# A change to a kernel

A Trainium2 kernel in raw Bass. Each change is traced through the code before it is run; then its result is given, and at the end why.

## The inputs

From the reference program:

~~~python
D_MODEL = 1024
BATCH = 1
SEQ = 128
DEPTH = 2
DEC_BATCH = 1
DEC_SEQ = 512
PAST_LEN = 256
GRID_W = 64
N_HEADS = 8
KV_HEADS = 2
HEAD_DIM = 64
Q_GROUP = N_HEADS // KV_HEADS
WINDOW = 128
BLOCK = 128
ROPE_THETA = 10000.0
R_HEADS = 8
R_HEAD = 64
RW = R_HEADS * R_HEAD
LORA_W = 64
LORA_A = 64
LORA_G = 128
ATT_Q = N_HEADS * HEAD_DIM
ATT_KV = KV_HEADS * HEAD_DIM
D_IN = ATT_Q + 2 * ATT_KV + 3 * RW
MIX_W = ATT_Q + RW
D_FF = 2816
N_EXPERTS = 8
TOP_K = 2
D_FF_EXPERT = 1408
N_DENSE = (DEPTH + 1) // 2
N_MOE = DEPTH // 2
NORM_EPS = 1e-6
GN_EPS = 64e-5
NEG_INF = -1e30
kernel_name = 'hybrid_dit_rwkv7_swa_prefix_step'
_drawn_inputs = setup_inputs
def setup_inputs(seed: int = 0) -> dict:
    key = jax.random.key(seed)
    ks = iter(jax.random.split(key, 48))
    def nrm(shape, scale):
        return jax.random.normal(next(ks), shape, jnp.float32) * scale
    D = D_MODEL
    return {
        'x_prompt': nrm((BATCH, SEQ, D), 1.0),
        'x_sample': nrm((DEC_BATCH, DEC_SEQ, D), 1.0),
        'cache_k': nrm((DEC_BATCH, DEPTH, PAST_LEN, KV_HEADS, HEAD_DIM), 1.0),
        'cache_v': nrm((DEC_BATCH, DEPTH, PAST_LEN, KV_HEADS, HEAD_DIM), 1.0),
        'state_rwkv': nrm((DEC_BATCH, DEPTH, 2, R_HEADS, R_HEAD, R_HEAD), 0.5),
        'c': nrm((DEC_BATCH, D), 1.0),
        'c_ctx': nrm((D,), 1.0),
        'w_mod': nrm((DEPTH, D, 6 * D), 0.5 * D ** -0.5),
        'b_mod': nrm((DEPTH, 6 * D), 0.02),
        'g_pre_mix': 1.0 + nrm((DEPTH, D), 0.1),
        'g_post_mix': 1.0 + nrm((DEPTH, D), 0.1),
        'g_pre_ffn': 1.0 + nrm((DEPTH, D), 0.1),
        'g_post_ffn': 1.0 + nrm((DEPTH, D), 0.1),
        'w_in': nrm((DEPTH, D, D_IN), D ** -0.5),
        'mu_shift': 0.5 + nrm((DEPTH, 3 * RW), 0.1),
        'w_o': nrm((DEPTH, MIX_W, D), MIX_W ** -0.5),
        'attn_sink': nrm((DEPTH, N_HEADS), 0.5),
        'rw_w0': -0.5 + nrm((DEPTH, 2, RW), 0.5),
        'rw_w1': nrm((DEPTH, 2, D, LORA_W), D ** -0.5),
        'rw_w2': nrm((DEPTH, 2, LORA_W, RW), 0.1 * LORA_W ** -0.5),
        'rw_a0': nrm((DEPTH, 2, RW), 0.5),
        'rw_a1': nrm((DEPTH, 2, D, LORA_A), D ** -0.5),
        'rw_a2': nrm((DEPTH, 2, LORA_A, RW), 0.5 * LORA_A ** -0.5),
        'rw_g1': nrm((DEPTH, D, LORA_G), D ** -0.5),
        'rw_g2': nrm((DEPTH, LORA_G, RW), LORA_G ** -0.5),
        'rw_k_k': 0.85 + nrm((DEPTH, RW), 0.05),
        'rw_k_a': 1.0 + nrm((DEPTH, RW), 0.05),
        'rw_r_k': nrm((DEPTH, R_HEADS, R_HEAD), 0.1),
        'rw_ln_g': 1.0 + nrm((DEPTH, RW), 0.1),
        'rw_ln_b': nrm((DEPTH, RW), 0.02),
        'ffn_w1': nrm((N_DENSE, D, D_FF), D ** -0.5),
        'ffn_w3': nrm((N_DENSE, D, D_FF), D ** -0.5),
        'ffn_w2': nrm((N_DENSE, D_FF, D), D_FF ** -0.5),
        'moe_router': nrm((N_MOE, D, N_EXPERTS), D ** -0.5),
        'moe_w1': nrm((N_MOE, N_EXPERTS, D, D_FF_EXPERT), D ** -0.5),
        'moe_w3': nrm((N_MOE, N_EXPERTS, D, D_FF_EXPERT), D ** -0.5),
        'moe_w2': nrm((N_MOE, N_EXPERTS, D_FF_EXPERT, D), D_FF_EXPERT ** -0.5),
    }
def setup_inputs(seed=0):
    import zlib
    import numpy as np
    out = dict(_drawn_inputs(seed))
    spreads = {}
    factors = {'attn_sink': 28.2, 'rw_w1': 2.679, 'rw_w2': 3.21, 'rw_ln_b': 3.372}
    for name, (base, spread) in spreads.items():
        noise = np.random.default_rng([zlib.crc32(name.encode()), seed]).standard_normal(out[name].shape)
        drawn = base * np.exp(spread * noise) if base else spread * noise
        out[name] = __import__('jax').numpy.asarray(drawn.astype(out[name].dtype))
    for name, factor in factors.items():
        out[name] = (out[name] * factor).astype(out[name].dtype)
    return out
~~~

## The kernel

This version passes the check below. Parts that the changes do not touch are left out, as marked.

~~~python
from contextlib import ExitStack
import numpy as np
import concourse.bass as bass
from concourse import mybir
ALU = mybir.AluOpType
ACT = mybir.ActivationFunctionType
AX = mybir.AxisListType
F32 = mybir.dt.float32
F32R = mybir.dt.float32r
I32 = mybir.dt.int32
BF16 = mybir.dt.bfloat16
P = 128
D = 1024
KC = D // P
CTX = 128
LAT = 512
T = CTX + LAT
NT = T // P
DEPTH = 2
# ... lines 20 to 22 left out
NPAIR = RH // 2
# ... lines 24 to 33 left out
FT = DFF // P
FE = DFE // P
# ... lines 36 to 82 left out
def constants():
    c = np.zeros((P, NCON), np.float32)
    def put(name, a):
        at, w = CON[name]
# ... lines 87 to 106 left out
    tok = np.arange(LAT)
# ... lines 108 to 116 left out
    same = (s // HD == t // HD).astype(np.float32)
# ... lines 118 to 140 left out
class Signals:
    def __init__(self, name, sem):
        self.name, self.sem, self.count, self.last = name, sem, {}, None
    def sig(self, what):
        self.count[what] = self.count.get(what, 0) + 1
        self.last = (self.sem[what], self.count[what])
        return self.sem[what], 1
    def own_last_of(self, what):
        return self.sem[what], self.count[what]
# ... lines 150 to 153 left out
def build(nc, blocks, x_all, small, cond, sinkrows, router, low2, cache_k, cache_v, state, consts,
          y_all, new_k, new_v, new_state, h_rows, y_rows, h_plain):
    ctx = ExitStack()
    with ctx:
        def sb(name, shape, dt=F32):
            return ctx.enter_context(nc.sbuf_tensor(name, shape, dt))
# ... lines 160 to 165 left out
        w2 = sb("w2", [P, 3, 512])
# ... lines 167 to 174 left out
        hpar = sb("hpar", [P, 64])
# ... lines 176 to 184 left out
        ps = ctx.enter_context(nc.psum_tensor("ps", [P, 8, 512], F32))
        sem = {n: ctx.enter_context(nc.semaphore(n)) for n in SEMS}
        ring_sem = [ctx.enter_context(nc.semaphore(f"block_in{i}")) for i in range(RING)]
# ... lines 188 to 215 left out
        zlow = take(3 * T, c=3, t=T)
# ... lines 217 to 243 left out
        lw = take(T)
        cum = take(T)
        ka_m = cum.rearrange("p (i h t) -> p i h t", i=NT, h=2)
        kdt = take(T)
# ... lines 248 to 280 left out
        at = cursor[0]
# ... lines 282 to 412 left out
        msk = small2[:, 40:80].rearrange("p (i e) -> p i e", i=NT)
        nstat = small2[:, 80:100]
        pstat = small2[:, 200:220]
        phs = small2[:, 220:253].rearrange("p (b j) -> p b j", b=3)
        attst = small2[:, 110:190].rearrange("p (b a h) -> p b a h", b=4, a=5)
        rstat = small2[:, 150:200]
        def pair(n):
            return ps[:, 2 * n:2 * n + 2, :].rearrange("p b c -> p (b c)")
# ... lines 421 to 426 stand in the diff
            nc.tensor.matmul(dst, w_hi, m_hi, start=start, stop=False)
            nc.tensor.matmul(dst, w_hi, m_lo, start=False, stop=False)
            return nc.tensor.matmul(dst, w_lo, m_hi, start=False, stop=stop)
        def mm640_split(nc, n, w_hi, w_lo, h_hi, h_lo, start, stop):
            for h in range(2):
                sl = slice(320 * h, 320 * h + 320)
                mm = mm_split(nc, pair_r(n)[:, sl], w_hi, w_lo, h_hi[:, sl], h_lo[:, sl], start, stop)
            return mm
        def mm640(nc, n, lhsT, rhs, start, stop, rows=P):
            nc.tensor.matmul(pair(n)[0:rows, 384:512], lhsT, rhs[:, 0:CTX], start=start, stop=stop)
            return nc.tensor.matmul(pair(n)[0:rows, 512:1024], lhsT, rhs[:, CTX:T], start=start, stop=stop)
# ... lines 438 to 452 left out
        FIN = 2 * DEPTH - 1
# ... lines 454 to 464 left out
        def query_tiles(t):
            c = heads_of(t)
            return slice(c[0][0], c[-1][0] + 1)
# ... lines 468 to 471 left out
        def key_blocks(g, blkq):
            if blkq < 0:
                return ["ctx"]
# ... lines 475 to 510 left out
        def rows64(n):
            return slice(64 * n, 64 * n + 64)
# ... lines 513 to 516 left out
        def q_at(d, j):
            first, second, lat = scan_order(d)
# ... lines 519 to 626 left out
        def _(pe):
# ... lines 628 to 742 left out
            def scores(l, t):
# ... lines 744 to 751 left out
                tok = slice((blkq + 1) * P, (blkq + 2) * P)
# ... lines 753 to 764 left out
                two = slice(CTX + own[0] * P, CTX + (own[0] + 2) * P)
# ... lines 766 to 773 left out
                put(1, a1, kcT[rows64(1), :])
                put(0, a0, kcT[rows64(0), :])
                put(1, a1 + PAST, kT[rows64(1), two])
                put(0, a0 + PAST, kT[rows64(0), two])
# ... lines 778 to 796 left out
            def attend(l, t):
# ... lines 798 to 804 left out
                for k in range(len(heads) // 2):
                    for j in range(m):
                        for h in (2 * k, 2 * k + 1):
                            g = heads[h][1]
                            mm = nc.tensor.matmul(ps[rows64(g), 7, k * P:(k + 1) * P], value_op(g, key_blocks(g, blkq)[j]),
                                                  probT[:, t % 2, h * nk + j * P:h * nk + (j + 1) * P], start=j == 0, stop=j == m - 1)
                mm.then_inc(sem["at_o"], 1)
            def att_phase(l):
# ... lines 813 to 820 left out
                nc.tensor.transpose(ps[:, 6, PAST:PAST + P], kT[:, 0:CTX], ident)
                for i in range(NT):
                    mm = nc.tensor.transpose(pair640(3)[:, i * P:(i + 1) * P], vT[:, i * P:(i + 1) * P], ident)
                mm.then_inc(sem["kc_tr"], 1)
                for t in range(2, N_ATT + 4):
                    if t == N_ATT + 2:
                        turn_sums(2 * l, 1, kk_rows)
                    if t == N_ATT + 3:
                        pe.wait_ge(sem["tw_ev"], unit_at(l, 0) + 1)
                        low(unit_at(l, 0), 1, 2)
# ... lines 831 to 836 left out
                    if 3 <= t < N_ATT + 3:
                        turn_probs(l, t - 3, 1)
                    if t >= 4:
                        attend(l, t - 4)
                    if 3 <= t < N_ATT + 3:
                        turn_probs(l, t - 3, 2)
                    if t == N_ATT + 1:
                        pe.wait_ge(sem["at_exp"], l * N_ATT + N_ATT - 1)
# ... lines 845 to 853 stand in the diff
                    mm = nc.tensor.transpose(pair640(3)[:, i * P:(i + 1) * P], rkv[:, 8 + (n // 2) % NPAIR, i * P:(i + 1) * P], ident)
                mm.then_inc(sem["vt_tr"], 1)
            def keep_clock(bank, n):
                for _ in range(n):
                    nc.tensor.matmul(ps[:, bank, :], ident, C("cos"), start=True, stop=True)
            def spread(dst, src):
                for i in range(NT):
                    mm = nc.tensor.transpose(dst[:, i * P:(i + 1) * P], src[:, i * P:(i + 1) * P], ident)
                return mm
            def head_sums(n, dst, src, what):
                for c in range(NPAIR):
                    pe.wait_ge(sem[what], n // 2 * NPAIR + c + 1)
                    r = slice(32 * c, 32 * c + 32)
                    nc.tensor.matmul(pair(dst)[r, 384:512], C("head_sel32"), src[:, c, 0:CTX], start=True, stop=True)
                    mm = nc.tensor.matmul(pair(dst)[r, 512:1024], C("head_sel32"), src[:, c, CTX:T], start=True, stop=True)
                mm.then_inc(sem["sums_mm"], 1)
            def turn_sums(n, dst, src):
                pe.wait_ge(sem["sums_ev"], n + 1)
                for i in range(NT):
                    mm = nc.tensor.transpose(pair640(dst)[:, i * P:(i + 1) * P], src[:, i * P:(i + 1) * P], ident)
# ... lines 874 to 886 left out
            def kk_rows_of(l, c, dst):
                pe.wait_ge(sem["spread_ev"], 8 * l + c + 1)
                spread(pair640(dst), kk_spr[c]).then_inc(sem["kk_mm"], 1)
            def gram_back(a, b0, b1):
                for i in range(NT):
                    for b in range(2):
                        for h in range(2):
                            r = rows64(h)
                            mm = nc.tensor.matmul(ps[rows64(b), (b0, b1)[h], chunk(i)], ra[r, 1, 2 * i + b, :], b_dec[r, chunk(2 * i + b)], start=True, stop=True)
                mm.then_inc(sem["gr_mm"], 1)
            def gram(a, half, b0, b1, lhs):
                for n, i in enumerate(half_tiles(half)):
                    for b in range(2):
                        j = 2 * i + b
                        for h in range(2):
                            r = rows64(h)
                            mm = nc.tensor.matmul(ps[rows64(b), (b0, b1)[h], n * P:(n + 1) * P], lhs[r, chunk(j)],
                                                  ra[r, decay_slots(a), j, :], start=True, stop=True)
                mm.then_inc(sem["gr_mm"], 1)
            def through_w(b, half, b0, b1):
                for n, i in enumerate(half_tiles(half)):
                    for h in range(2):
                        for p in range(2):
                            r = rows64(p)
                            mm = nc.tensor.matmul(ps[rows64(h), (b0, b1)[p], n * P:(n + 1) * P], wu[r, i, h, 0, :],
                                                  bb[r, i, h, decay_slots(b), :].rearrange("p w t -> p (w t)"), start=True, stop=True)
                mm.then_inc(sem["mt_mm"], 1)
            def rwkv_first(l, it):
# ... lines 915 to 920 left out
                if b is not None:
                    pe.wait_ge(sem["lv1_ev"], LV1_UNIT * (b + 1))
                    pe.wait_ge(sem["mv_ev"], b + 1)
                    pe.wait_ge(sem["tk_ev"], 3 * (b + 1))
                    for i in range(NT):
                        for h in range(2):
                            for p in range(2):
                                r = rows64(p)
# ... lines 929 to 986 left out
                for i in range(NT):
                    for h in range(2):
                        for p in range(2):
                            r = rows64(p)
# ... lines 991 to 997 left out
            def level_product(i, at, b, lhs, rhs, swap):
                for q_to in range(2):
                    for q in range(2):
                        s = q ^ q_to if swap else q_to
                        to = q_to if swap else q
                        mm = nc.tensor.matmul(ps[rows64(to), 2 * b + s, at:at + CH], lhs[rows64(q), i, s, :], rhs[rows64(q), i, s, :], start=True, stop=True)
                return mm
            def level_block(a, level, b):
                tiles, swap = half_tiles(b), 2 <= level <= 5
                if level == 1 and b == 0:
                    pe.wait_ge(sem["gr_ev"], 5 * a + 3)
                    pe.wait_ge(sem["tk_ev"], 3 * a + 1)
                elif level == 1:
                    pe.wait_ge(sem["tk_ev"], 3 * a + 3)
# ... lines 1012 to 1017 left out
                if level <= 5:
                    for n, i in enumerate(tiles):
                        mm = level_product(i, CH * (len(tiles) + n), b, n_m, nt_m, swap)
                if level <= 4:
                    for n, i in enumerate(tiles):
                        mm = level_product(i, CH * n, b, nt_m, n_m, swap)
                if level >= 2:
# ... lines 1025 to 1028 left out
                    for n, i in enumerate(x_tiles(b)):
                        mm = level_product(i, CH * (2 * len(tiles) + n), b, s_m[level % 2] if swap else nt_m, xt, swap)
                mm.then_inc(sem["lv_mm"], 1)
            def scan_step(b, s):
                d = b % 2
                first, second, lat = scan_order(d)
# ... lines 1035 to 1042 left out
                j = lat[s - 1]
                for h in range(2):
                    r = rows64(h)
                    mm = nc.tensor.matmul(ps[r, 5, 0:CH], mt[r, j, :], q_at(d, j)[r, :], start=True, stop=True)
                if s == 1:
                    for h in range(2):
                        r = rows64(h)
                        mm = nc.tensor.matmul(ps[r, 5, CH:2 * CH], mt[r, second, :], q_at(d, second)[r, :], start=True, stop=True)
                mm.then_inc(sem["sc_mm"], 1)
            def rwkv_second(l, it):
                a, b, n = unit_at(l, it), unit_at(l, it - 1), unit_at(l, it + 1)
                for s in range(1, 13):
                    if a is not None:
                        level_block(a, (s + 1) // 2, (s + 1) % 2)
                    if b is not None and s <= SCAN:
                        if s == 1 and a is not None:
                            pe.wait_ge(sem["tk_ev"], 3 * a + 2)
# ... lines 1060 to 1078 stand in the diff
                    if a is not None and s == 4 and n is not None:
                        pe.wait_ge(sem["ta_ev"], n + 1)
                        pe.wait_ge(sem["vt_ev"], n // 2 + 1)
                    for k, (m, (blocks_at, row_at, turn_at)) in enumerate(zip(mod_groups(a), mod_slots(a))):
                        for q in range(4):
                            if blocks_at[q] == s:
                                mod_block(q, 6 + k)
                        if turn_at == s:
                            mod_turn(m, 6 + k)
                    if b is not None and s == 9:
                        pe.wait_ge(sem["sc_ev"], SCAN * (b + 1))
                        v, kr = vtk[:, (b // 2) % 2, :, :, :], kr_m[:, b % 2, :, :, :]
                        for i in range(NT):
                            for h in range(2):
                                for p in range(2):
                                    r = rows64(p)
                                    nc.tensor.matmul(ps[rows64(h), (4, 5)[p], chunk(i)], v[r, i, h, :], kr[r, i, h, :],
                                                     start=i == 0, stop=False, skip_group_check=True)
                        for i in range(NT):
                            for h in range(2):
                                for p in range(2):
                                    r = rows64(p)
                                    mm = nc.tensor.matmul(ps[rows64(h), (4, 5)[p], chunk(i)], wu[r, i, h, 1, :], bb[r, i, h, own_slot(b), :],
                                                          start=False, stop=False, skip_group_check=True)
                        mm.then_inc(sem["yu_mm"], 1)
                    if b is not None and s == 10:
                        pe.wait_ge(sem["yu_mm"], b + 1)
                        for i in range(NT):
                            for p in range(2):
                                for h in range(2):
                                    r = rows64(h)
# ... lines 1110 to 1120 left out
            def gn_mean(l, c, dst):
                mm640(nc, dst, C("head_mean"), oT[:, 4 + c, :], True, True).then_inc(sem["gn_mean_mm"], 1)
            def gn_bonus(l, c, dst):
                pe.wait_ge(sem["gn_sel"], l * NPAIR + c + 1)
                pe.wait_ge(sem["kr_prod"], l * NPAIR + c + 1)
                mm640(nc, dst, bon_sel[:, c, :], rkv[:, 4 + c, :], True, True).then_inc(sem["gn_bon_mm"], 1)
# ... lines 1127 to 1141 left out
            def wo_part(l, i, h, fc):
                half, tok = slice(h * 512, (h + 1) * 512), slice(i * P, (i + 1) * P)
                mm = mm_split(nc, pair(i % 2)[:, half], oT_hi[:, fc, tok], oT_lo[:, fc, tok], w_wo[:, fc, half],
# ... lines 1145 to 1154 left out
            def gn_gate(l, c):
# ... lines 1156 to 1159 left out
                mm640(nc, 2, w2[:, 2, c * P:(c + 1) * P], zlow[:, 2, :], True, True).then_inc(sem["gn_mm"], 1)
            def gn_norm(l, c):
# ... lines 1162 to 1166 left out
                spread(pair640(3), spr[:, c % 2, :]).then_inc(sem["gn_mm"], 1)
# ... lines 1168 to 1247 left out
            def ff_down(g, f0, f1):
                for h in range(2):
                    for j in range(f0 // 2, f1 // 2):
                        w_h, w_l = ffn_high(used[0]), first_split()
                        for f in (2 * j, 2 * j + 1):
                            half = slice(f % 2 * 512, (f % 2 + 1) * 512)
                            for i in range(NT):
# ... lines 1255 to 1260 left out
                                tok = slice(i * P, (i + 1) * P)
# ... lines 1262 to 1264 left out
            def ff_last(g, f0, f1):
                first, n = used[0], (f1 - f0) // 2
                held = [(ffn_high(first + d), ring_lo[:, (first + d) % RING, :]) for d in range(2 * n)]
                for i in range(NT):
                    tok = slice(i * P, (i + 1) * P)
                    def part(h, f):
# ... lines 1271 to 1306 left out
                nc.tensor.matmul(ps[:, 1, 0:NT * NE], C("before"), msk.rearrange("p i e -> p (i e)"), start=True, stop=False, skip_group_check=True)
# ... lines 1308 to 1465 left out
        def _(act):
# ... lines 1467 to 1492 left out
            def norm_out(k, kc):
# ... lines 1494 to 1498 left out
                A((hT_route if k == 3 else hT)[:, kc, to], pair(turn_pair(k, kc))[:, at], ACT.Identity, bias=mod[:, k // 2, sh + kc, g:g + 1],
                        scale=gpre[:, w, kc, g:g + 1]).then_inc(*E.sig("norm_ev_act"))
# ... lines 1501 to 1508 left out
            def proj_phase(l):
# ... lines 1510 to 1515 left out
                for o in range(PROJ_B):
# ... lines 1517 to 1520 left out
                    if o < 4:
                        A(qT[:, o, :], src, ACT.Copy, scale=HD ** -0.5).then_inc(*E.sig("proj_ev_act"))
# ... lines 1523 to 1526 left out
                    elif o < 18:
                        j = o - 6
                        pr = praw[:, j % 2, :]
                        if j < 2:
                            for z in (0, 129, 642):
                                A(pr[:, z:z + 1], C("ones")[:, 0:1], ACT.Copy, scale=0.0).then_inc(*E.sig("act_step"))
                        else:
                            act.wait_ge(sem["proj_ev_dve"], 13 * l + j - 1)
                        A(pr[:, 1:129], src[:, 0:CTX], ACT.Copy, scale=hpar[:, j:j + 1]).then_inc(*E.sig("act_step"))
                        A(pr[:, 130:642], src[:, CTX:T], ACT.Copy, scale=hpar[:, j:j + 1]).then_inc(*E.sig("proj_ev_act"))
                    elif o == 18:
                        A(zlow[:, 0, :], src, ACT.Tanh).then_inc(*E.sig("proj_ev_act"))
                    elif o == 19:
                        A(zlow[:, 1, :], src, ACT.Copy).then_inc(*E.sig("proj_ev_act"))
                    else:
                        A(zlow[:, 2, :], src, ACT.Tanh, scale=0.5).then_inc(*E.sig("proj_ev_act"))
# ... lines 1543 to 1550 left out
            def probs(l, t, h):
                nk = n_keys(query_block(t))
                last = h == len(heads_of(t)) - 1
                A(prob[:, t % 3, h * nk:(h + 1) * nk], score(t, h), ACT.Exp, bias=attst[:, t % 4, 0, h:h + 1],
                  accum_out=attst[:, t % 4, 2, h:h + 1]).then_inc(*E.sig("at_exp" if last else "act_step"))
            def att_phase(l):
                mod_row(MOD_ATT[l], 7)
                for t in range(N_ATT + 3):
                    u = t - 1
                    if 0 <= u < N_ATT:
# ... lines 1561 to 1563 left out
                        A(stat(u, 3), stat(u, 1), ACT.Exp).then_inc(*E.sig("act_step"))
# ... lines 1565 to 1573 left out
                    if t in KEY_SQUARE_AT:
                        c = KEY_SQUARE_AT[t]
                        A(oT[:, 4 + c, :], rkv[:, 4 + c, :], ACT.Square, scale=PR(l, "k_k", c)).then_inc(*E.sig("kk_prod"))
                    if t == N_ATT + 1:
                        rows_out(2 * l, 0, kk_rows)
                    if t == 1:
                        act.wait_ge(sem["kc_tr"], l + 1)
                        A(kcT[:, :], ps[:, 6, 0:PAST], ACT.Copy).then_inc(*E.sig("act_step"))
                        A(kctok[:, :], ps[:, 6, PAST:PAST + P], ACT.Copy).then_inc(*E.sig("act_step"))
                        A(vtok[:, :, :].rearrange("p i c -> p (i c)"), pair640(3), ACT.Copy).then_inc(*E.sig("kc_ev"))
            def rows_out(n, src, dst):
                act.wait_ge(sem["sums_mm"], n + 1)
                A(dst, pair640(src), ACT.Copy).then_inc(*E.sig("sums_ev"))
# ... lines 1587 to 1589 left out
            def rwkv_start(l):
# ... lines 1591 to 1593 left out
                spread(0, 0, kk_spr[0]).then_inc(*E.sig("spread_ev"))
                key_affine(n)
                values_ev(n)
                for k in range(3):
                    exps(n, k, None)
                mod_row(MOD_OPEN[l][0], 2)
                for c in range(1, NPAIR):
                    spread(0, c, kk_spr[c]).then_inc(*E.sig("spread_ev"))
# ... lines 1602 to 1611 stand in the diff
                A(lw[:, :], lw[:, :], ACT.Copy, bias=-HALF_DECAY, scale=-HALF_DECAY).then_inc(*E.sig("lw_ev"))
                act.wait_ge(sem["low_mm"], 2 * n + 2)
# ... lines 1614 to 1620 stand in the diff
                if n >= 1:
                    act.wait_ge(sem["tk_tr"], 3 * n)
                A(k_dec[:, :], kdt[:, :], ACT.Identity, bias=hpar[:, 36 + c:37 + c], scale=hpar[:, 32 + c:33 + c]).then_inc(*E.sig("kd_aff"))
            def values_ev(n):
                act.wait_ge(sem["vt_tr"], n // 2 + 1)
                A(vtk[:, (n // 2) % 2, :, :, :].rearrange("p i h t -> p (i h t)"), pair640(3), ACT.Copy).then_inc(*E.sig("vt_ev"))
            def exp_before(dst, scale):
                A(dst[:, :, 0:1], C("ones")[:, 0:NCH].unsqueeze(2), ACT.Copy).then_inc(*E.sig("act_step"))
                return A(dst[:, :, 1:CH], by_chunk(cum)[:, :, 0:CH - 1], ACT.Exp, scale=scale)
            def exps(n, k, b):
                d = n % 2
                if k == 0:
# ... lines 1633 to 1635 left out
                    ins = A(k_dec[:, :], cum[:, :], ACT.Exp, scale=-1.0) if d == 0 else exp_before(by_chunk(k_dec), 1.0)
                if k == 1:
                    ins = exp_before(ra[:, 1, :, :], 1.0) if d == 0 else A(ra[:, 1, :, :], by_chunk(cum), ACT.Exp, scale=-1.0)
# ... lines 1639 to 1644 left out
            def rwkv_first(l, it):
# ... lines 1646 to 1652 left out
                if b is not None:
# ... lines 1654 to 1659 left out
                    else:
                        act.wait_ge(sem["dec_ph"], b + 1)
                        A(qf[:, 1, :], st_in[:, c, d, :], ACT.Copy, scale=phs[:, b % 3, NCH:NCH + 1]).then_inc(*E.sig("qf_ev"))
# ... lines 1663 to 1666 left out
                if a is not None:
                    act.wait_ge(sem["tk_tr"], 3 * a + 1)
                    for s in range(2):
# ... lines 1670 to 1672 left out
                        ins.then_inc(*E.sig("tk_ev" if s else "act_step"))
                    for n, (dst, b0, b1) in enumerate(((btok, 4, 5), (ktok, 2, 3))):
                        act.wait_ge(sem["tk_tr"], 3 * a + 2 + n)
                        for s in range(2):
# ... lines 1677 to 1679 left out
                            ins.then_inc(*E.sig("tk_ev" if s else "act_step"))
                    act.wait_ge(sem["mv_mm"], a + 1)
                    for h in range(2):
                        ins = A(amv[:, :, h, 1, :], per_head(6, 7)[:, h, :, :], ACT.Copy)
                        ins.then_inc(*E.sig("mv_ev" if h else "act_step"))
            def rwkv_second(l, it):
                a, b, n = unit_at(l, it), unit_at(l, it - 1), unit_at(l, it + 1)
                for s in range(1, 13):
                    level, half = (s + 1) // 2, (s + 1) % 2
                    if a is not None and level <= 5:
# ... lines 1690 to 1694 left out
                        if level <= 4:
                            done = "n1_ev" if half else "lv0_ev" if level == 1 else "act_step"
# ... lines 1697 to 1732 left out
            def gn_phase(l):
# ... lines 1734 to 1749 left out
                for n in range(16):
                    A(mix_diags[:, n, :], ident, ACT.Copy, scale=gpost[:, 0, n % 8, n // 8:n // 8 + 1]).then_inc(*E.sig("rowvec_diag"))
# ... lines 1752 to 1769 left out
            def wo_phase(l):
# ... lines 1771 to 1773 left out
                for i in range(NT):
# ... lines 1775 to 1791 left out
                    if l == 0 and i == 0:
                        for m in range(16):
                            A(ff_diags[:, m, :], ident, ACT.Copy, scale=gpost[:, 1, m % 8, m // 8:m // 8 + 1]).then_inc(*E.sig("rowvec_diag"))
# ... lines 1795 to 1807 left out
            def fin_diags(n, m):
                for j in range(n, m):
                    A((fin_diag1 if j >= 8 else fin_diag0)[:, j % 8, :], ident, ACT.Copy,
                      scale=gpost[:, 1, j % 8, j // 8:j // 8 + 1]).then_inc(*E.sig("rowvec_diag"))
# ... lines 1812 to 1817 left out
            def dense_phase(l):
                first = FFN_AT[l]
                ff_w_hi(first + 2)
                for g, (f0, f1) in enumerate(FF_GROUPS):
                    for f in range(f0, f1):
# ... lines 1823 to 1826 left out
                        A(ftmp[:, f % 2, :], pair_r(ff_pair(g, f, 0)), ACT.Tanh, scale=0.5).then_inc(*E.sig("eh_th"))
# ... lines 1828 to 1853 left out
            def route_phase():
                act.wait_ge(sem["rt_lg"], 1)
                A(logit_rows, pair640(0), ACT.Copy).then_inc(*E.sig("rt_row"))
# ... lines 1857 to 1864 left out
                for j in range(NT):
                    A(gate[:, j, :], lg[:, j, :], ACT.Exp, bias=rstat[:, j:j + 1]).then_inc(*E.sig("rt_exp"))
# ... lines 1867 to 1874 left out
            def turn_ev(n, s):
                act.wait_ge(sem["selt_tr"], turns_before(n) + s + 1)
                A(selT[:, s, :], pair640(3 if n else 1), ACT.Copy).then_inc(*E.sig("selt_ev"))
            def hidden(k, f, more):
# ... lines 1879 to 1883 left out
                A(ftmp[:, f % 2, 0:n], u_sum[:, 0:n], ACT.Tanh, scale=0.5).then_inc(*E.sig("eh_th"))
# ... lines 1885 to 1918 left out
            def first_back(i):
                act.wait_ge(sem[("back_in0", "back_in1")[i % 2]], 32 * (i // 2 + 1))
                A(fo[:, i, :], yback[:, i % 2, 0, :], ACT.Copy, scale=wgt[:, 0, i:i + 1]).then_inc(*E.sig("back_sc"))
# ... lines 1922 to 1936 left out
            for l in range(DEPTH):
                if l == 0:
                    act.wait_ge(sem["cond_in"], 64)
                    A(tiny[:, 0:16], condT[:, :, :].rearrange("p a b -> p (a b)"), ACT.Tanh, scale=0.5).then_inc(*E.sig("act_step"))
# ... lines 1941 to 1970 left out
        def _(dve):
# ... lines 1972 to 1988 left out
            def x_lo(low, x_f, high):
                x_split[0] += 1
                dve.wait_ge(sem["x_hi"], x_split[0])
                V.tensor_tensor(low, x_f, high, ALU.subtract).then_inc(*E.sig("x_lo"))
# ... lines 1993 to 2001 left out
            def post_scale(l, w):
                gt, gpo, what = [(16, "g_post_mix", "mix_gate"), (40, "g_post_ffn", "dve_step")][w]
                V.tensor_tensor(gpost[:, w, :, :], mod[:, l, gt:gt + 8, :],
                                PR(l, gpo).unsqueeze(2).broadcast_to([P, 8, 2]), ALU.mult).then_inc(*E.sig(what))
            def mod_phase(l):
                if l == 0:
                    dve.wait_ge(sem["consts_in"], 16)
                    dve.wait_ge(sem["cond_in"], 64)
                    dve.wait_ge(sem["act_step"], 1)
# ... lines 2011 to 2021 left out
                V.tensor_scalar(hpar[:, 0:12], PR(l, "mu"), 0.5, None, ALU.mult).then_inc(*E.sig("dve_step"))
                V.tensor_scalar(hpar[:, 16:24], PR(l, "w0"), 0.5, None, ALU.mult).then_inc(*E.sig("dve_step"))
                V.tensor_scalar(hpar[:, 24:32], PR(l, "a0"), 0.5, None, ALU.mult).then_inc(*E.sig("dve_step"))
                V.tensor_scalar(hpar[:, 32:36], PR(l, "k_a"), 0.5, None, ALU.mult).then_inc(*E.sig("dve_step"))
                V.tensor_scalar(hpar[:, 36:40], PR(l, "k_a"), -0.5, 1.0, ALU.mult, ALU.add).then_inc(*E.sig("dve_step"))
                V.tensor_scalar(hpar[:, 40:52], PR(l, "mu"), -1.0, 1.0, ALU.mult, ALU.add).then_inc(*E.sig("dve_step"))
# ... lines 2028 to 2047 left out
            def proj_phase(l):
# ... lines 2049 to 2052 left out
                for o in range(PROJ_B):
# ... lines 2054 to 2057 left out
                    if 6 <= o < 18:
# ... lines 2059 to 2061 left out
                        V.tensor_tensor(sh[:, 0:CTX], pr[:, 0:128], pr[:, 2:130], ALU.add).then_inc(*E.sig("dve_step"))
                        V.tensor_tensor(sh[:, CTX:T], pr[:, 129:641], pr[:, 131:643], ALU.add).then_inc(*E.sig("dve_step"))
                        dve.wait_ge(*E.own_last())
                        V.scalar_tensor_tensor(rkv[:, j, :], pair_r(o % 4), hpar[:, 40 + j:41 + j], sh[:, :], ALU.mult, ALU.add).then_inc(*E.sig("proj_ev_dve"))
                    elif o == 20:
                        V.tensor_scalar(zlow[:, 2, :], zlow[:, 2, :], 0.5, 0.5, ALU.mult, ALU.add).then_inc(*E.sig("proj_ev_dve"))
# ... lines 2068 to 2119 left out
            def rsqrt_sums(n, src, scale, eps):
                r, t, v = [rw_s[:, k, :, :].rearrange("p i h -> p (i h)") for k in (0, 1, 3)]
                dve.wait_ge(sem["sums_tr"], n + 1)
                V.tensor_scalar(rw_s[:, 3, :, :].rearrange("p i (c h) -> p i c h", h=2),
                                pair640(src).rearrange("p (i c k) -> p i c k", i=NT, c=NPAIR)[:, :, :, 0:2], scale, eps, ALU.mult, ALU.add).then_inc(*E.sig("dve_step"))
# ... lines 2125 to 2151 left out
            def key_rows(l, c, src):
                dve.wait_ge(sem["kk_mm"], l * NPAIR + c + 1)
                V.scalar_tensor_tensor(oT[:, 4 + c, :], rkv[:, 4 + c, :], PR(l, "k_k", c), pair640(src), ALU.mult, ALU.mult).then_inc(*E.sig("kk_done"))
# ... lines 2155 to 2161 left out
            def rwkv_first(l, it):
                a, b = unit_at(l, it), unit_at(l, it - 1)
                if a is not None:
                    up, low, upd = ("lt", "gt", "le") if a % 2 == 0 else ("gt", "lt", "ge")
                    dve.wait_ge(sem["gr_mm"], 5 * a + 1)
                    V.tensor_tensor(by_head(nt_m), per_head(6, 7), spread5(C(low)), ALU.mult).then_inc(*E.sig("gr_ev"))
# ... lines 2168 to 2177 left out
                if b is not None:
                    c, d = (b // 2) % NPAIR, b % 2
                    first, second, lat = scan_order(d)
# ... lines 2181 to 2200 left out
            def rwkv_second(l, it):
                a, b, n = unit_at(l, it), unit_at(l, it - 1), unit_at(l, it + 1)
                for s in range(1, 13):
                    level, half = (s + 1) // 2, (s + 1) % 2
                    if b is not None and s <= SCAN:
                        c, d = (b // 2) % NPAIR, b % 2
                        first, second, lat = scan_order(d)
# ... lines 2208 to 2245 left out
            def prep(l, n, s, a):
# ... lines 2247 to 2257 left out
                if s == 5:
                    dve.wait_ge(sem["ta_ev"], n + 1)
# ... lines 2260 to 2262 left out
                    V.scalar_tensor_tensor(b_dec[:, :], kdt[:, :], 1.0, kk, ALU.add, ALU.mult).then_inc(*E.sig("dve_step"))
                if s == 6:
                    dve.wait_ge(sem["kd_aff"], n + 1)
                    dve.wait_ge(*E.own_last_of("dve_step"))
                    V.tensor_tensor(kdt[:, :], k_dec[:, :], kr, ALU.mult).then_inc(*E.sig("kd_ev"))
# ... lines 2268 to 2270 left out
                if s == 9:
                    dve.wait_ge(sem["rw_ops"], 4 * n + 1)
                    dve.wait_ge(sem["kd_ev"], n + 1)
                    V.tensor_tensor(k_dec[:, :], kdt[:, :], k_dec[:, :], ALU.mult).then_inc(*E.sig("rw_ops"))
# ... lines 2275 to 2294 left out
            def gn_center(l, c, src):
                y = oT[:, 4 + c, :]
                dve.wait_ge(sem["gn_mean_mm"], l * NPAIR + c + 1)
                V.tensor_tensor(y, y, pair640(src), ALU.subtract).then_inc(*E.sig("gn_cent"))
            def gn_bonus(l, c, src):
                bon = rkv[:, 8 + c, :]
                dve.wait_ge(sem["gn_bon_mm"], l * NPAIR + c + 1)
                V.tensor_tensor(bon, bon, pair640(src), ALU.mult).then_inc(*E.sig("gn_bon"))
# ... lines 2303 to 2313 left out
            def gn_pair(l, c):
# ... lines 2315 to 2317 left out
                V.scalar_tensor_tensor(y, y, PR(l, "ln_g", c), pair640(3), ALU.mult, ALU.mult).then_inc(*E.sig("gn_used"))
# ... lines 2319 to 2322 left out
                V.tensor_tensor(y, y, pair640(2), ALU.mult).then_inc(*E.sig("gn_used"))
# ... lines 2324 to 2683 left out
        def _(pool):
# ... lines 2685 to 2694 left out
            def power(dst, src, rows, n, what):
                nc.gpsimd.tensor_tensor(dst, src, C("power", rows)[:, 0:n], ALU.pow).then_inc(sem[what], 1)
# ... lines 2697 to 2737 left out
            def rwkv_phase(l):
                for it in range(UNITS):
# ... lines 2740 to 2746 left out
                    if a % 2 == 0:
                        if it >= 1:
                            pool.wait_ge(sem["kr_prod"], a // 2)
                        nc.gpsimd.tensor_copy(kds[:, :], kdt[:, :]).then_inc(sem["kds_ev"], 1)
                    else:
                        pool.wait_ge(sem["kds_ev"], a)
                        nc.gpsimd.tensor_tensor(kds[:, :], kds[:, :], kdt[:, :], ALU.add).then_inc(sem["kds_ev"], 1)
# ... lines 2754 to 2767 left out
            for l in range(DEPTH):
# ... lines 2769 to 2772 left out
                pool.dma_start(w2[:, :, :], low2[l]).then_inc(sem["misc_in"], 16)
# ... lines 2774 to 2810 left out
            for i in range(NT):
                pool.wait_ge(sem["post_x"], post_before(2 * DEPTH - 1) + i + 1)
                store(y_all[i * P:(i + 1) * P, :], x[:, i, :])
            pool.wait_ge(sem["results_out"], n_out[0])
def kernel(**a):
# ... lines 2816 to 2818 left out
    def cols(w):
        k, n = w.shape
        return w.reshape(k // P, P, n // P, P).transpose(2, 1, 0, 3).reshape(n // P, P, -1)
    def chan(v):
        return v.reshape(-1, P).T
    def modulation(l):
        return a["w_mod"][l].reshape(4, 2, P, MOD_G, 512).transpose(3, 0, 2, 1, 4).reshape(MOD_B, P, D)
    heads = np.arange(NH).reshape(2, 4).T.reshape(-1)
    qcols = (heads[:, None] * HD + np.arange(HD)[None, :]).reshape(-1)
    w_mod = np.concatenate([modulation(0), modulation(1)], 0)
    blocks, small = [], []
    for l in range(DEPTH):
        w_in = a["w_in"][l]
        if l == 0:
            blocks.append(w_mod[:4 * MOD_FIRST])
        else:
# ... lines 2835 to 2841 stand in the diff
        wo = a["w_o"][l]
        blocks.append(np.concatenate([wo[qcols], wo[512:]], 0).reshape(8, P, D))
        if l == 0:
            w1, w3 = cols(a["ffn_w1"][0]), cols(a["ffn_w3"][0])
            up = np.stack([w1, w3], 1)
            w2 = a["ffn_w2"][0].reshape(FT // 2, 2, P, 2, 512).transpose(3, 0, 2, 1, 4)
            for f0, f1 in FF_GROUPS:
                blocks.append(up[f0:f1].reshape(-1, P, D))
                blocks.append(w2[:, f0 // 2:f1 // 2].reshape(-1, P, D))
        else:
            for e in range(NE):
                w1, w3 = cols(a["moe_w1"][0, e]), cols(a["moe_w3"][0, e])
                w2 = a["moe_w2"][0, e].reshape(FE, P, D)
                seq = []
                for f in range(FE + 1):
                    if f < FE:
                        seq += [w1[f], w3[f]]
                    if f >= 1:
                        seq.append(w2[f - 1])
                blocks.append(np.stack(seq))
# ... lines 2862 to 2868 stand in the diff
        "small": np.concatenate(small, 1),
        "cond": np.stack([chan(a["c_ctx"]), chan(a["c"][0])], 2),
        "sinkrows": np.broadcast_to(a["attn_sink"].reshape(1, -1), (P, DEPTH * NH)),
        "router": a["moe_router"][0].reshape(KC, P, NE).transpose(1, 0, 2),
        "low2": low2,
        "cache_k": a["cache_k"][0].reshape(DEPTH, PAST, KVH * HD),
        "cache_v": a["cache_v"][0].reshape(DEPTH, PAST, KVH * HD),
        "state": a["state_rwkv"][0].reshape(DEPTH, 2, NPAIR, 2, HD, HD).transpose(0, 3, 5, 2, 1, 4).reshape(DEPTH, P, NPAIR, 2, HD),
# ... lines 2877 to 2884 left out
    for name, shape in (("y_all", (T, D)), ("new_k", (DEPTH, CTX, KVH * HD)), ("new_v", (DEPTH, CTX, KVH * HD)),
                        ("new_state", (DEPTH, 2, NPAIR, P, HD))):
# ... lines 2887 to 2892 left out
    return (y[:CTX].reshape(1, CTX, D), y[CTX:].reshape(1, LAT, D),
            r["out_new_k"].reshape(1, DEPTH, CTX, KVH, HD), r["out_new_v"].reshape(1, DEPTH, CTX, KVH, HD),
            r["out_new_state"].reshape(1, DEPTH, 2, RH, HD, HD).transpose(0, 1, 2, 3, 5, 4))
~~~

## The check

Each version is built for the chip and then run in the instruction-level simulator with its race detector on. The run must end, and the outputs must be finite and agree with the reference within bounds. A version can fail by a data race, a semaphore race, a deadlock, NaN or inf, wrong values, a read of memory that it has not written, or a refusal by the build. The simulator fills memory that was never written with NaN and refuses most reads of bytes that still belong to an earlier tile.

## Change 1, to the kernel above

~~~diff
--- before.py
+++ after.py
@@ -421,6 +421,8 @@
         def pair640(n):
             return pair(n)[:, 384:1024]
         flat = ps.rearrange("p b c -> p (b c)")
+        LOW_PART = [(slice(0, 320), slice(320, T)), (slice(0, 448), slice(448, T))]
+        low_parts = [(ps[:, 6, 0:320], ps[:, 7, 0:320]), (ps[:, 4, 0:448], ps[:, 6, 320:512])]
         def pair_r(n):
             return pair(n)[:, 192:832]
         def mm_split(nc, dst, w_hi, w_lo, m_hi, m_lo, start, stop):
@@ -845,9 +847,18 @@
                         head_sums(2 * l, 0, oT[:, 4:8, :], "kk_prod")
                         pe.wait_ge(sem["at_exp"], l * N_ATT + N_ATT)
                         low(unit_at(l, 0), 0, 2)
+            def low_pair(n):
+                c, d = (n // 2) % NPAIR, n % 2
+                for part in range(2):
+                    for k in range(2):
+                        r = rows64((d + k) % 2)
+                        tok, dst = LOW_PART[k][part], low_parts[k][part]
+                        mm = nc.tensor.matmul(dst, w2[r, k, c * P:(c + 1) * P], zlow[r, k, tok], start=True, stop=True)
+                        if part == 1:
+                            mm.then_inc(sem["low_mm"], 1)
             def low(n, k, dst):
                 c, d = (n // 2) % NPAIR, n % 2
-                r = rows64(d)
+                r = rows64((d + k) % 2)
                 mm640(nc, dst, w2[r, k, c * P:(c + 1) * P], zlow[r, k, :], True, True).then_inc(sem["low_mm"], 1)
             def values(n):
                 for i in range(NT):
@@ -1060,19 +1071,17 @@
                         scan_step(b, s)
                         if a is None:
                             gn_early(l, s)
-                    if n is not None and s in (1, 2):
-                        if s == 1:
-                            pe.wait_ge(sem["mv_ev"], a + 1)
-                        if s == 2:
-                            pe.wait_ge(sem["tw_ev"], n + 1)
-                        low(n, s - 1, 3)
+                    if n is not None and s == 1:
+                        pe.wait_ge(sem["mv_ev"], a + 1)
+                        pe.wait_ge(sem["tk_ev"], 3 * a + 2)
+                        low_pair(n)
                     if n is not None and n % 2 == 0 and s == 3:
                         pe.wait_ge(sem["ta_ev"], n + 1)
                         values(n)
                     if it == 0 and s in KK_AT:
                         c = KK_AT[s]
                         if c == 1:
-                            pe.wait_ge(sem["tk_ev"], 3 * a + 2)
+                            pe.wait_ge(sem["ta_ev"], n + 1)
                         else:
                             pe.wait_ge(sem["kk_done"], l * NPAIR + c)
                         kk_rows_of(l, c, 2)
@@ -1602,10 +1611,10 @@
                 mod_row(MOD_OPEN[l][1], 1)
             def decays(n, src):
                 c, d = (n // 2) % NPAIR, n % 2
-                act.wait_ge(sem["low_mm"], 2 * n + 1)
+                act.wait_ge(sem["low_mm"], 2 * n + (1 if src == 2 else 2))
                 if n >= 1:
                     act.wait_ge(sem["dec_cum"], 2 * n)
-                A(lw[:, :], pair640(src), ACT.Tanh, bias=hpar[:, 16 + 4 * d + c:17 + 4 * d + c], scale=0.5).then_inc(*E.sig("tw_ev"))
+                A(lw[:, :] if src == 2 else lw.rearrange("p (b t) -> p b t", b=2), pair640(src) if src == 2 else ps[:, 6:8, 0:320], ACT.Tanh, bias=hpar[:, 16 + 4 * d + c:17 + 4 * d + c], scale=0.5).then_inc(*E.sig("tw_ev"))
             def decay_rest(n, src):
                 c, d = (n // 2) % NPAIR, n % 2
                 act.wait_ge(sem["tw_ev"], n + 1)
@@ -1614,7 +1623,12 @@
                 if n >= 1:
                     act.wait_ge(sem["rw_ops"], 4 * n - 2)
                     act.wait_ge(sem["kds_ev"], n)
-                A(kdt[:, :], pair640(src), ACT.Tanh, bias=hpar[:, 24 + 4 * d + c:25 + 4 * d + c], scale=0.5).then_inc(*E.sig("ta_ev"))
+                bias = hpar[:, 24 + 4 * d + c:25 + 4 * d + c]
+                if src == 2:
+                    A(kdt[:, :], pair640(src), ACT.Tanh, bias=bias, scale=0.5).then_inc(*E.sig("ta_ev"))
+                else:
+                    for part, what in enumerate(("act_step", "ta_ev")):
+                        A(kdt[:, LOW_PART[1][part]], low_parts[1][part], ACT.Tanh, bias=bias, scale=0.5).then_inc(*E.sig(what))
             def key_affine(n):
                 c = (n // 2) % NPAIR
                 act.wait_ge(sem["ta_ev"], n + 1)
@@ -2835,7 +2849,7 @@
             blocks.append(w_mod[4 * MOD_MID:4 * MOD_EDGE])
         blocks.append(cols(w_in[:, qcols]))
         blocks.append(cols(w_in[:, 512:]))
-        for w in (a["rw_w1"][l], a["rw_a1"][l]):
+        for w in (a["rw_w1"][l], a["rw_a1"][l][::-1]):
             blocks.append(cols(np.concatenate([w[0], w[1]], 1)))
         blocks.append(cols(a["rw_g1"][l]))
         blocks.append(w_mod[4 * MOD_FIRST:4 * MOD_MID] if l == 0 else w_mod[4 * MOD_EDGE:])
@@ -2862,7 +2876,7 @@
         small += [chan(v) for v in (a["b_mod"][l], a["g_pre_mix"][l], a["g_post_mix"][l], a["g_pre_ffn"][l],
                                     a["g_post_ffn"][l], a["mu_shift"][l], a["rw_w0"][l], a["rw_a0"][l], a["rw_k_k"][l],
                                     a["rw_k_a"][l], a["rw_r_k"][l], a["rw_ln_g"][l], a["rw_ln_b"][l])]
-    low2 = np.stack([a["rw_w2"].reshape(DEPTH, P, 512), a["rw_a2"].reshape(DEPTH, P, 512), a["rw_g2"]], 2)
+    low2 = np.stack([a["rw_w2"].reshape(DEPTH, P, 512), a["rw_a2"][:, ::-1].reshape(DEPTH, P, 512), a["rw_g2"]], 2)
     ins = {
         "blocks": np.concatenate(blocks, 0),
         "x_all": np.concatenate([a["x_prompt"][0], a["x_sample"][0]], 0),
~~~

### Trace

1. The hunks, in order.
 - New tables: `LOW_PART` gives token splits 320/320 and 448/192. `low_parts` gives bank 6 [0:320] and bank 7 [0:320] for k=0, then bank 4 [0:448] and bank 6 [320:512] for k=1.
 - PE: new `low_pair(n)`, four matmuls with `low_mm` on the two of part 1. `low` now takes rows `(d + k) % 2`.
 - PE `rwkv_second`: `low` at s=1 and s=2 becomes `low_pair` at s=1. The `tw_ev` wait goes and a `tk_ev` wait of 3a+2 arrives. The c==1 key-row wait changes from `tk_ev` to `ta_ev` n+1.
 - ACT `decays`: `low_mm` target 2n+2 when src is not 2, and a two-bank read into `lw`.
 - ACT `decay_rest`: `kdt` written in two pieces, signalled `act_step` then `ta_ev`.
 - Host: `rw_a1` and `rw_a2` have their two directions swapped.

2. Shapes and token coverage. For k=0, tokens 0:320 go to bank 6 and 320:640 to bank 7. For k=1, 448 tokens go to bank 4 and 192 to bank 6 columns 320:512, exactly 192 columns. Every matmul has at most 512 fp32 columns and stays in one bank. `lw.rearrange("p (b t) -> p b t", b=2)` is [128, 2, 320], matching `ps[:, 6:8, 0:320]`, so b=0 holds the first 320 tokens. The two `kdt` pieces cover 0:448 and 448:640. Legal and complete.

3. Do the rows still select the right direction? `rw_a1[l][::-1]` is concatenated as [direction 1, direction 0], so `zlow[0:64, 1]` holds direction 1. `rw_a2[:, ::-1].reshape(DEPTH, P, 512)` puts direction 1 in rows 0:64 of `w2[:, 1]`. For d=0, k=1 the rows are 64:128, direction 0 on both operands; for d=1 they are 0:64, direction 1. The k=0 rows remain `rows64(d)`, with `rw_w1`/`rw_w2` unswapped. The biases use 24+4d+c and come from `rw_a0`, also unswapped. `low` applies the same rule for the first unit, so its path agrees too.

4. Does bank 6, written by two row tiles, collide? The order for d=0 is:
 - M1: rows 0:64, bank 6, 320 columns.
 - M2: rows 64:128, bank 4, 448 columns.
 - M3: rows 0:64, bank 7, 320 columns.
 - M4: rows 64:128, bank 6, 192 columns.

 The Trainium skill's PSUM page says different row tiles must not write one bank at the same time, and its TensorE page says matmuls start and end in program order. M3 uses M1's rows, so it streams after M1. M4 uses M2's rows and streams after M2's 448 columns. M1 finishes streaming at 320, leaving 128 column times for the array drain. M2 and M3 sit in banks 4 and 7 and meet neither. The overlap is excluded by the split; only a detector stricter than this timing would object.

5. Does M4's `start=True` destroy M1's result? It clears written bits over the whole of bank 6, not data. M1 was a single start/stop group with nothing more to accumulate. Its 320 columns survive for ACT.

6. `low_mm` counts. Before, unit n gave increments 2n+1 and 2n+2 from two `low` calls. Now M3 gives 2n+1 and M4 gives 2n+2. For n=1 these are 3 and 4; for a middle n=4, 9 and 10; for n=7, 15 and 16. `decays` reads bank 6 only after 2n+2, hence after M4, so ACT does not read the bank while M4 writes it. The first unit keeps src 2, 2n+1, and the old interleaving with `tw_ev`. The caller's src argument in `rwkv_second` is on left-out lines; the old destination was 3.

7. Are banks 4, 6 and 7 free when `low_pair` starts? `btok` is copied from banks 4 and 5. ACT's `tk_ev` rises once per tensor, so 3a+2 marks that copy finished. `amv` is copied from 6 and 7, and `mv_ev` a+1 marks it. Both waits precede `low_pair`. At a=0 they are 2 and 1; at a=3, 11 and 4; at a=6, 20 and 7. Left-out rows of `rwkv_first` could hold another bank-4 user; none printed does.

8. Who touches these banks before ACT has read them? The printed scan matmuls use bank 5. Level products use `2 * b + s`, banks 0 to 3. `values(n)` at s=3 writes pair 3 and waits `ta_ev` n+1. That increment sits on the second `kdt` piece, ACT is a strict FIFO, and `decay_rest` itself waits `tw_ev`; so all of `lw`, bank 4 and bank 6 reads precede it. At s=4 PE waits `ta_ev` n+1 for every n. `yu` uses banks 4 and 5 only at s=9. Modulation blocks use banks 6 and 7; their slots are left out, but pair 3 was occupied until `ta_ev` before the change as well.

9. The removed `tw_ev` wait at s=2. It protected pair 3 from the second `low` overwriting the first result. The second result now has its own columns, written before ACT is released, so nothing is left to protect.

10. Key rows at it=0 write `pair640(2)`: bank 4 columns 384:512 and bank 5. That overlaps M2's columns 384:448, so ACT's `kdt` read must come first. The new `ta_ev` n+1 wait does that. The replaced 3a+2 condition is already met on PE at s=1. Later c values follow `kk_done` of the previous one.

11. Can that wait hang? `ta_ev` n+1 needs ACT `decay_rest`, which needs `low_mm` 2n+2 (issued at s=1) and `rw_ops`, `kds_ev` from unit n-1, as before. PE already blocked on the same value at s=4, so only c==1 placed at an earlier step would be new. `KK_AT` and the ACT step order are left out; no printed line closes a cycle.

12. Two ACT writes of `kdt`: disjoint columns on one engine, after the same `rw_ops`, `kds_ev` waits. Readers `key_affine`, DVE s=5 and Pool come through `ta_ev`, on the later piece in a strict FIFO. The added `act_step` goes through `E.sig`, which counts it; the one printed absolute use is value 1 at the start.

13. Weighing. Rows, tokens and counts agree, and each printed reuse of banks 4, 6 and 7 is behind a wait. The riskiest access is M4 into bank 6 after M1 from the other row tile, closed by `LOW_PART` with 448 against 320. The remaining risk is the unprinted position of `KK_AT`. The forecast is a pass.

Verdict before the run: it passes the check (chance of passing: 79 in 100).

### Result

The version failed with a data race.

~~~text
PsumBankConflict: PSUM bank conflict (core 0): PE WRITE(ps) and the earlier PE WRITE(ps) both use PSUM bank 6, partitions 0-31, and nothing orders them: the earlier instruction is PE instruction #1732 and engine PE is only synchronized with PE instructions through #1707. PSUM collision: two Tensor Engine matmuls from different row tiles (stationary operands at SBUF partitions 64 and 0, tiling mode 64x128) write the same PSUM bank quadrant (partitions 0-127 and 0-127) without ordering. The PE array runs different row tiles of one tiling mode concurrently; on trn2 this is NRT error 1004 (PSUM_COLLISION) at 4 or more fp32 columns per matmul and silently wrong sums at 1-2 columns.
Prior Instruction I-5783 :  PE Matmult wait:S[tk_ev]>=2 out=[dt.float32@ps_set+3072:[[4096, 128], [1, 320]]] in=[dt.float32@arena_set+2063872:[[32128, 64], [1, 320]], dt.float32@w2_set+98304:[[1536, 64], [1, 128]]] start_tensor_calc=True stop_tensor_calc=True tile_size=(64, 128) tile_position=(64, 0) 
Current Instruction I-5786 :  PE Matmult out=[dt.float32@ps_set+3392:[[4096, 128], [1, 192]]] in=[dt.float32@arena_set+8768:[[32128, 64], [1, 192]], dt.float32@w2_set+512:[[1536, 64], [1, 128]]] start_tensor_calc=True stop_tensor_calc=True tile_size=(64, 128) tile_position=(0, 0)  update:S[low_mm]++1
~~~

## Trying a fix

The prior write I-5783 waits `tk_ev` >= 2, so a=0 and n=1. Its output 3072 is bank 6 column 0 and its `w2` offset 98304 = 64 * 1536 is partition 64: M1 of step 4. The current I-5786, output 3392 = 3072 + 320, partition 0, is M4. `low_parts` and the rows `(d + k) % 2` set this off. Step 4 takes queue order and column counts as ordering; row tiles run concurrently, so neither is. PE must know M1 complete before M4. Counting M1 instead of M3 in `low_mm` lets PE wait for 2n+1, here 3, while M2 and M3 keep other banks; each unit still adds two. In printed code, banks 4 and 7 get one row tile each here, and `low` for the first unit has `tw_ev` between its halves.

~~~diff
--- before.py
+++ after.py
@@ -854,6 +854,8 @@
                         r = rows64((d + k) % 2)
                         tok, dst = LOW_PART[k][part], low_parts[k][part]
+                        if part == 1 and k == 1:
+                            pe.wait_ge(sem["low_mm"], 2 * n + 1)
                         mm = nc.tensor.matmul(dst, w2[r, k, c * P:(c + 1) * P], zlow[r, k, tok], start=True, stop=True)
-                        if part == 1:
+                        if part == k:
                             mm.then_inc(sem["low_mm"], 1)
             def low(n, k, dst):
~~~

M1 raises `low_mm` to 2n+1 on completion, and M4 starts only behind that count, so bank 6 sees its row tiles in turn. The wait needs only M1, issued earlier, so it cannot hang. M4 still brings 2n+2, the count `decays` and `decay_rest` need, and completes after M2 and M3. The remaining risk is a second fault behind the first: left-out users of bank 4 in later iterations, or the place of `KK_AT`. A pass is likely. Chance of passing: 82 in 100.

The patched version passed the check.

The pass confirms that ordering the first matmul's write of bank 6 before the fourth's is enough for the check. The patch cures the fault and keeps the change: only the overlap of the fourth matmul with an unfinished first is given up, while the second and third need no wait. The run does not test the patch's wait and its moved increment apart. It does settle the forecast's worry about bank 4 and `KK_AT` for this check; the patched version was not run on a chip.

## Why change 1 failed

The rule is on the Trainium skill's PSUM page: different row tiles may not access one bank at the same time, and software must synchronise them. Before the change both `low` calls used `rows64(d)`, one row tile, and `tw_ev` stood between them.

Harm on a chip is unclear: real collisions are measured when such matmuls overlap, but the 448-column matmul may keep these two apart.

The trace in hindsight. Step 4 found the exact pair and the rule, then closed it with "The overlap is excluded by the split". The 128 column times of slack were the trace's own estimate, not a completion order. The printed code shows the gap: in the failing version the increment runs only for `part == 1`, and `low_pair` contains no wait between its matmuls. The step even named "a detector stricter than this timing" and set it aside.

Step 4 is written out for d=0; the reported pair is n=1, so d=1 and the rows 64:128 come first, with the same pairing.

Step 9, "nothing is left to protect", is false: with the k=1 rows swapped, two row tiles now write bank 6, and the removed `tw_ev` wait had held the second `low` until the first had completed. It could not simply be kept before the fourth matmul, since `decays` now waits for `low_mm` 2n+2, which that matmul itself raises. Step 13 repeats step 4, and its "each printed reuse of banks 4, 6 and 7 is behind a wait" is false for the fourth matmul's write of bank 6. The semaphore counts in steps 6 and 7 hold up on recounting for the failing version; in the patched version the first matmul, not the third, gives 2n+1.

To carry over. When a change moves matmuls onto different row tiles, or drops a wait between such matmuls, list every pair from different row tiles that writes one PSUM bank in the same 32-partition quadrant. For each pair in one tiling mode, require a wait, direct or through another engine, or an explicit drain, that holds the second until the first has completed; disjoint columns and differing column counts do not order them.
